# Decoder block with gated recurrence, masked attention, MLP and final norm

A Trainium2 kernel in raw Bass, and a series of changes to it. Each change is traced through the code, then its result is given.

Weights stream in by DMA as eight chunks per unit; ScalarE's `cast` rounds each chunk into `w_hi`, VectorE's `split` writes the remainder into `w_lo`, and TensorE multiplies both into alternating `acc` banks. Static loops and `Fori` loops step through the recurrent branch, its projection, attention, the merge, the output projection and an MLP. Most stages are ordered by counting semaphores such as `lo_ready`, `chunks_multiplied`, `acc_free` and `pe_turned`, whose awaited values come from unit, turn and column numbers. GpSimd builds constants, the `iota` distances and small recurrence terms, and VectorE turns the distances into `count` and `dist` for the attention heads. At the end `resid` is scaled by the final norm and stored in four column blocks.

## The inputs

The reference program's inputs, by name, type and shape:

~~~text
x: float32 [1, 256, 2048]
norm_mix_g: float32 [1, 2048]
w_in: float32 [1, 2048, 14336]
conv_w: float32 [1, 4, 2048]
conv_b: float32 [1, 2048]
lru_wa: float32 [1, 16, 128, 128]
lru_ba: float32 [1, 2048]
lru_wx: float32 [1, 16, 128, 128]
lru_bx: float32 [1, 2048]
lru_lambda: float32 [1, 2048]
w_proj_attn: float32 [1, 2048, 2048]
w_proj_lru: float32 [1, 2048, 2048]
w_out: float32 [1, 2048, 2048]
norm_mlp_g: float32 [1, 2048]
w_up: float32 [1, 2048, 8192]
w_down: float32 [1, 8192, 2048]
norm_final_g: float32 [2048]
~~~

## The kernel

This version passes the check below. Parts that the changes do not touch are left out, as marked.

~~~python
from contextlib import ExitStack
import concourse.bass as bass
from concourse import mybir
F32 = mybir.dt.float32
F32R = mybir.dt.float32r
I32 = mybir.dt.int32
ALU = mybir.AluOpType
ACT = mybir.ActivationFunctionType
AX_X = mybir.AxisListType.X
ds = bass.ds
P = 128
SEQ = 256
TB = SEQ // P
D = 2048
KT = D // P
NC = 512
COLS = D // NC
HC = NC // P
CHUNKS = 8
CK = KT // CHUNKS
RING = 4
AHEAD = RING
F = 4 * D
GROUPS = F // D
CONV_W = 4
PAD = CONV_W - 1
HEADS = 16
QK_SCALE = float(P) ** -0.5
LRU_C = 8.0
EPS = 1e-6
MASKED = -1e30
U_LRU = 0
U_PLRU = U_LRU + 3 * COLS
U_ATT = U_PLRU + COLS
U_PATT = U_ATT + 4 * COLS
U_OUT = U_PATT + COLS
U_MLP = U_OUT + COLS
T_X = 0
T_LRU = T_X + COLS
T_ATT = T_LRU + 2 * COLS
T_MERGE = T_ATT + 2 * COLS
T_H = T_MERGE + COLS
T_HID = T_H + COLS
SCRATCH = 3 * HC * SEQ + (HC + 2) * 3 * P
ROWS = ["conv0", "conv1", "conv2", "conv3", "norm_mlp_g", "conv_b", "lru_ba", "lru_bx", "lru_lambda"]
COL = {name: KT * n for n, name in enumerate(ROWS)}
SPLIT_CREDIT = CHUNKS
FREE = 1
class Chain:
    def __init__(self, eng, sem):
        self.eng, self.sem, self.n, self.offset = eng, sem, 0, 0
    def link(self, instruction):
        self.n += 1
        instruction.then_inc(self.sem, 1)
        self.eng.wait_ge(self.sem, self.n + self.offset)
    def enter(self, i, per):
        self.start, self.per, self.offset = self.n, per, i * per
    def leave(self, iterations):
        assert self.n - self.start == self.per, (self.n - self.start, self.per)
        self.n, self.offset = self.start + self.per * iterations, 0
def build(nc, x, norm_mix_g, w_in, conv_w, conv_b, lru_wa, lru_ba, lru_wx, lru_bx, lru_lambda,
          w_proj_attn, w_proj_lru, w_out, norm_mlp_g, w_up, w_down, norm_final_g, out):
    with ExitStack() as ctx:
        def sb(name, shape, dt=F32):
            return ctx.enter_context(nc.sbuf_tensor(name, shape, dt))
        def sem(name):
            return ctx.enter_context(nc.semaphore(name))
# ... lines 68 to 98 left out
        ROW = SEQ + 8
        xr_pad = scratch[:, 0:HC * ROW].rearrange("p (b t) -> p b t", b=HC)
        def lru_tile(n):
            a = HC * ROW + n * tile
            return scratch[:, a:a + tile].rearrange("p (b t) -> p b t", b=HC)
# ... lines 104 to 114 left out
        acc = [[ctx.enter_context(nc.psum_tensor(f"acc{p}{t}", [P, NC], F32)) for t in range(TB)] for p in range(2)]
        aux = [ctx.enter_context(nc.psum_tensor(f"aux{n}", [P, NC], F32)) for n in range(4)]
        mlp_gain = prm[:, COL["norm_mlp_g"]:COL["norm_mlp_g"] + KT]
        def head_bank(h):
            return aux[(2 + h) % 4]
# ... lines 120 to 123 left out
        gain_landed, gain_turned, gain_ready = sem("gain_landed"), sem("gain_turned"), sem("gain_ready")
        prm_landed, gf_landed, gate_w_landed, stored = sem("prm_landed"), sem("gf_landed"), sem("gate_w_landed"), sem("stored")
        id_zero, id_ready, iota_ready, slopes_ready, masks_ready = (
            sem(n) for n in ("id_zero", "id_ready", "iota_ready", "slopes_ready", "masks_ready"))
        prm_turned, prm_ready, abs_ready, exp_l_ready, lru_prm_ready = (
            sem(n) for n in ("prm_turned", "prm_ready", "abs_ready", "exp_l_ready", "lru_prm_ready"))
        squares_ready, var_ready, root_ready, rnorm_ready = (
            sem(n) for n in ("squares_ready", "var_ready", "root_ready", "rnorm_ready"))
        block_ready, pe_turned, turned_act, turned_dve = (sem(n) for n in ("block_ready", "pe_turned", "turned_act", "turned_dve"))
        conv_begun, xc_ready, gates_done, gates_read, r_ready, a_ready = (
            sem(n) for n in ("conv_begun", "xc_ready", "gates_done", "gates_read", "r_ready", "a_ready"))
        a_sq_ready, m2_ready, root_gelu, lru_y, lru_y_hi, lru_y_lo = (
            sem(n) for n in ("a_sq_ready", "m2_ready", "root_gelu", "lru_y", "lru_y_hi", "lru_y_lo"))
        scores_done, max_ready, exp_done, p_ready, pt_done, pt_read, pv_done, y_hi, y_lo = (
            sem(n) for n in ("scores_done", "max_ready", "exp_done", "p_ready", "pt_done", "pt_read", "pv_done", "y_hi", "y_lo"))
        final_ready = sem("final_ready")
        shares_ready = sem("shares_ready")
        dve_chain, pool_chain = sem("dve_chain"), sem("pool_chain")
        Q, K, V, XR, XG, GA, GL = (n * D for n in range(7))
        def value(unit, per_unit, add):
            base, i, per = unit
            return per_unit * base + add + i * (per_unit * per)
        def pair(unit):
            return unit[0] % 2
        def read_out(unit):
            base, i, per = unit
            assert per % 2 == 0
            return FREE + base // 2 + 1 + i * (per // 2)
        def mlp_groups(eng, group):
            group((U_MLP, 0, 0), T_HID, first=True)
            with eng.Fori(0, GROUPS - 2) as i:
                group((U_MLP + 2 * COLS, i, 2 * COLS), T_HID + COLS + i * COLS)
            group((U_MLP + 2 * COLS * (GROUPS - 1), 0, 0), T_HID + COLS * (GROUPS - 1), last=True)
        block = ctx.enter_context(nc.Block())
        @block.sync
        def _(sp):
            def load_unit(unit, w, row, col):
                for j in range(CHUNKS):
                    sp.wait_ge(lo_ready, value(unit, CHUNKS, j + 1))
                    src = w[ds(row + j * CK * P, CK * P), ds(col, NC)].rearrange("(k p) n -> p k n", p=P)
                    sp.dma_start(raw[:, j], src).then_inc(raw_landed[j], 16)
            xv = x[0].rearrange("(b p) n -> p b n", p=P)
            for c in range(COLS):
                sp.dma_start(resid[:, :, c * NC:(c + 1) * NC], xv[:, :, c * NC:(c + 1) * NC]).then_inc(x_landed[c], 16)
            with sp.Fori(0, COLS // 2) as i:
                for half in range(2):
                    for n, part in enumerate((XR, XG, GL)):
                        load_unit((U_LRU + 3 * half + n, i, 6), w_in[0], 0, part + half * NC + i * (2 * NC))
                        if half == 0 and n == 0:
                            sp.wait_ge(gates_done, FREE + i * (2 * HC))
                            for hh in range(2):
                                for g, w in enumerate((lru_wa, lru_wx)):
                                    src = w[0, ds(i * (2 * HC) + hh * HC, HC)].rearrange("b i j -> i b j")
                                    sp.dma_start(gate_w[:, hh, :, g, :], src).then_inc(gate_w_landed, 16)
            with sp.Fori(0, COLS // 2) as i:
                for n in range(2):
                    load_unit((U_PLRU + n, i, 2), w_proj_lru[0], 0, n * NC + i * (2 * NC))
            with sp.Fori(0, COLS) as i:
                for n, part in enumerate((Q, K, V, GA)):
                    load_unit((U_ATT + n, i, 4), w_in[0], 0, part + i * NC)
            for c in range(COLS):
                load_unit((U_PATT + c, 0, 0), w_proj_attn[0], 0, c * NC)
            for c in range(COLS):
                load_unit((U_OUT + c, 0, 0), w_out[0], 0, c * NC)
            sp.wait_ge(block_ready, COLS)
            sp.dma_start(merged[:, 0, :], norm_final_g.rearrange("(a n) -> a n", a=1).broadcast_to([P, D])).then_inc(gf_landed, 16)
            with sp.Fori(0, GROUPS) as i:
                for n in range(COLS):
                    load_unit((U_MLP + n, i, 2 * COLS), w_up[0], 0, n * NC + i * D)
                for n in range(COLS):
                    load_unit((U_MLP + COLS + n, i, 2 * COLS), w_down[0], i * D, n * NC)
            ov = out[0].rearrange("(b p) n -> p b n", p=P)
            for c in range(COLS):
                sp.wait_ge(final_ready, c + 1)
                sp.dma_start(ov[:, :, c * NC:(c + 1) * NC], resid[:, :, c * NC:(c + 1) * NC]).then_inc(stored, 16)
            sp.wait_ge(stored, 16 * COLS)
        @block.gpsimd
        def _(pool):
            for buffer_free in (gates_done, gates_read, lru_y_lo, scores_done, pv_done, m2_ready, pt_done, y_lo,
                                *acc_free[0], *acc_free[1]):
                pool.sem_inc(buffer_free, FREE)
            nc.gpsimd.memset(ident[:, :], 0.0).then_inc(id_zero, 1)
            pool.wait_ge(id_zero, 1)
            nc.gpsimd.affine_select(out=ident[:, :], in_=ident[:, :], compare_op=ALU.not_equal, fill=1.0,
                                    base=0, pattern=[[-1, P]], channel_multiplier=1).then_inc(id_ready, 1)
            pool.dma_start(prm_rows[0:CONV_W * KT, 0, :], conv_w[0].rearrange("w (k p) -> (w k) p", p=P)).then_inc(prm_landed, 16)
            for n, src in enumerate((norm_mlp_g, conv_b, lru_ba, lru_bx, lru_lambda)):
                r = (CONV_W + n) * KT
                pool.dma_start(prm_rows[r % P:r % P + KT, r // P, :],
                               src[0].rearrange("(k p) -> k p", p=P)).then_inc(prm_landed, 16)
            for h in range(HEADS):
                last = nc.gpsimd.memset(slopes[:, h:h + 1], 2.0 ** (-8.0 * (h + 1) / HEADS))
            last.then_inc(slopes_ready, 1)
            link = Chain(pool, pool_chain).link
            e, s, s2, p = (small[:, n, :] for n in (1, 2, 3, 4))
            pool.wait_ge(shares_ready, 1)
            link(nc.gpsimd.tensor_tensor(s, s, e, ALU.mult))
            link(nc.gpsimd.tensor_tensor(s2, s, s, ALU.mult))
            link(nc.gpsimd.tensor_scalar(p, s2, 1.0 / 15, 1.0 / 13, ALU.mult, ALU.add))
            for odd in (11, 9, 7, 5, 3, 1):
                link(nc.gpsimd.tensor_tensor(p, p, s2, ALU.mult))
                link(nc.gpsimd.tensor_scalar(p, p, 1.0 / odd, None, ALU.add))
            link(nc.gpsimd.tensor_tensor(p, p, s, ALU.mult))
            lam = prm[:, COL["lru_lambda"]:COL["lru_lambda"] + KT]
            link(nc.gpsimd.tensor_scalar(s, lam, -1.0, 0.0, ALU.mult, ALU.max))
            link(nc.gpsimd.tensor_scalar(p, p, 2.0, None, ALU.mult))
            link(nc.gpsimd.tensor_tensor(p, p, s, ALU.add))
            nc.gpsimd.tensor_scalar(c_sp[:, 0, :], p, -LRU_C, None, ALU.mult)
            nc.gpsimd.tensor_scalar(c_sp[:, 1, :], p, LRU_C, None, ALU.mult)
            nc.gpsimd.tensor_scalar(neg_ba[:, :], prm[:, COL["lru_ba"]:COL["lru_ba"] + KT], -1.0, None, ALU.mult)
            nc.gpsimd.tensor_scalar(half_bx[:, :], prm[:, COL["lru_bx"]:COL["lru_bx"] + KT], 0.5, None,
                                    ALU.mult).then_inc(lru_prm_ready, 1)
            with pool.Fori(0, COLS) as c:
                pool.wait_ge(a_ready, c + 1)
                nc.gpsimd.tensor_tensor(a_sq, aa, aa, ALU.mult).then_inc(a_sq_ready, 1)
            pool.wait_ge(lru_y_lo, FREE + COLS)
            for n, base in enumerate((0, P, 0)):
                nc.gpsimd.iota(dist_i[:, n * P:(n + 1) * P], pattern=[[-1, P]], base=base,
                               channel_multiplier=1).then_inc(iota_ready, 1)
        @block.tensor
        def _(pe):
            def chunks(unit, first, last, hi, lo):
                for j in range(first, last):
                    pe.wait_ge(lo_ready, value(unit, CHUNKS, j + 1 + SPLIT_CREDIT))
                    for b in range(TB):
                        if j == 0:
                            pe.wait_ge(acc_free[pair(unit)][b], read_out(unit) - 1)
                        for kk in range(CK):
                            k = j * CK + kk
# ... lines 253 to 259 left out
            def turn(number, src, dve_reads, bank0=0):
                for b in range(2):
                    if dve_reads is not None:
                        pe.wait_ge(turned_act, number * 2 + b - 1)
                        pe.wait_ge(turned_dve, dve_reads + b - 1)
                    for k in range(2):
                        for t in range(TB):
                            tr = nc.tensor.transpose(aux[bank0 + b][:, k * SEQ + t * P:k * SEQ + (t + 1) * P],
                                                     src[:, t, (2 * b + k) * P:(2 * b + k + 1) * P], ident[:, :])
                    tr.then_inc(pe_turned, 1)
            def block_turn(number, unit, dve_reads):
                for b in range(TB):
                    pe.wait_ge(acc_free[pair(unit)][b], read_out(unit))
                turn(number, block_n, dve_reads)
            A, B = (bufa_hi, bufa_lo), (bufb_hi, bufb_lo)
# ... lines 275 to 341 left out
                def turn_probs(h):
                    pe.wait_ge(p_ready, head + h + 1)
                    for n in range(3):
                        tr = nc.tensor.transpose(head_bank(h)[:, n * P:(n + 1) * P], pr[:, h, n * P:(n + 1) * P], ident[:, :])
                    tr.then_inc(pt_done, 1)
                def times_values(h):
                    pe.wait_ge(pt_read, head + h + 1)
                    for b in range(TB):
                        pe.wait_ge(acc_free[pair(v)][b], read_out(v))
                    dst = head_bank(h)
                    nc.tensor.matmul(dst[:, 0:SEQ], v_n[:, 0, h * P:(h + 1) * P], pr_t[:, h % 2, 0:2 * P], start=True,
                                     stop=False, skip_group_check=True)
                    nc.tensor.matmul(dst[:, P:SEQ], v_n[:, 1, h * P:(h + 1) * P], pr_t[:, h % 2, 2 * P:3 * P], start=False,
                                     stop=True, skip_group_check=True).then_inc(pv_done, 1)
# ... lines 356 to 432 left out
        def _(act):
            def cast(unit, first, last):
                for ch in range(first, last):
                    j = ch % CHUNKS
                    act.wait_ge(raw_landed[j], value(unit, 16, 16 * (ch // CHUNKS + 1)))
                    if ch >= RING:
                        act.wait_ge(chunks_multiplied, value(unit, CHUNKS, ch - RING + 1))
                    nc.scalar.activation(w_hi[:, j % RING], raw[:, j], ACT.Copy).then_inc(hi_ready, 1)
            def acc_done(unit):
                act.wait_ge(chunks_multiplied, value(unit, CHUNKS, CHUNKS))
            def block_out(unit, turn, factor):
                acc_done(unit)
                act.wait_ge(rnorm_ready, 1)
                act.wait_ge(pe_turned, turn * 2)
                nc.scalar.activation(block_n[:, 0, :], acc[pair(unit)][0][:, :], ACT.Copy,
                                     scale=rnorm[:, factor, 0:1]).then_inc(acc_free[pair(unit)][0], 1)
# ... lines 449 to 461 left out
            def turn_copy(turn, dst):
                act.wait_ge(pe_turned, turn * 2 + 1)
                nc.scalar.activation(dst[:, 0:2], aux[0][:, :].rearrange("p (k t) -> p k t", k=2), ACT.Copy).then_inc(turned_act, 2)
            def root(n):
                act.wait_ge(var_ready, n)
                nc.scalar.activation(rtmp[:, 1, :], rtmp[:, 0, :], ACT.Sqrt).then_inc(root_ready, 1)
# ... lines 468 to 480 left out
            with act.Fori(0, COLS // 2) as i:
                for half in range(2):
# ... lines 483 to 489 left out
                    cast(xg, 4, 5)
                    act.wait_ge(lru_y_lo, FREE + col)
                    turn_copy(turn, xr_pad[:, :, 8:ROW])
                    act.wait_ge(turned_act, turn * 2 + 2)
                    act.wait_ge(turned_dve, 2 * T_LRU + 2 + 2 * half + i * 4)
                    for b in range(HC):
                        last = nc.scalar.activation(xc[:, b, :], xr_pad[:, b, 8:ROW], ACT.Identity,
                                                    scale=prm[:, ds(COL["conv3"] + b + blk, 1)],
                                                    bias=prm[:, ds(COL["conv_b"] + b + blk, 1)])
                    last.then_inc(conv_begun, 1)
                    cast(xg, 5, 10)
                    act.wait_ge(lru_prm_ready, 1)
                    for b in range(HC):
                        act.wait_ge(gates_done, FREE + blk + b + 1)
                        nc.scalar.activation(rr[:, b, :], aux[2 + b % 2][:, 0:SEQ], ACT.Exp, scale=-1.0,
                                             bias=neg_ba[:, ds(blk + b, 1)])
                        nc.scalar.activation(ti[:, b, :], aux[2 + b % 2][:, SEQ:2 * SEQ], ACT.Tanh, scale=0.5,
                                             bias=half_bx[:, ds(blk + b, 1)]).then_inc(gates_read, 1)
                        if b == 1:
                            cast(xg, 10, 11)
# ... lines 510 to 512 left out
                    for b in range(HC):
                        act.wait_ge(r_ready, blk + b + 1)
                        nc.scalar.activation(aa[:, b, :], rr[:, b, :], ACT.Exp, scale=c_sp[:, 0, ds(blk + b, 1)])
                        last = nc.scalar.activation(rr[:, b, :], rr[:, b, :], ACT.Tanh, scale=c_sp[:, 1, ds(blk + b, 1)])
                    last.then_inc(a_ready, 1)
                    cast(gl, 6, 8)
                    act.wait_ge(m2_ready, FREE + col + 1)
                    nc.scalar.activation(rr, rr, ACT.Sqrt).then_inc(root_gelu, 1)
                    for b in range(2):
                        act.wait_ge(pe_turned, turn * 2 + 3 + b)
                        nc.scalar.activation(xc[:, 2 * b:2 * b + 2, :], aux[b][:, :].rearrange("p (k t) -> p k t", k=2),
                                             ACT.Gelu_apprx_tanh).then_inc(turned_act, 1)
                    cast(gl, 8, 11)
                    act.wait_ge(lru_y, col + 1)
                    nc.scalar.activation(bufb_hi[:, ds(blk, HC), :], ti, ACT.Copy).then_inc(lru_y_hi, 1)
                    acc_done(gl)
                    for b in range(TB):
                        nc.scalar.activation(merged[:, b, ds(half * NC + i * (2 * NC), NC)], acc[pair(gl)][b][:, :], ACT.Tanh,
                                             scale=rnorm[:, 2, b:b + 1]).then_inc(acc_free[pair(gl)][b], 1)
                    cast(gl, 11, 12)
            with act.Fori(0, COLS // 2) as i:
                for n in range(2):
                    cast((U_PLRU + n, i, 2), 4, 12)
            act.wait_ge(masks_ready, 1)
            with act.Fori(0, COLS) as i:
                q, k, v, ga = ((U_ATT + n, i, 4) for n in range(4))
                turn = T_ATT + i * 2
                head = i * HC
                def exps(h):
                    act.wait_ge(max_ready, head + h + 1)
                    nc.scalar.activation(pr[:, h, 0:P], pr[:, h, 0:P], ACT.Exp, bias=negmax[:, h, 0:1])
                    nc.scalar.activation(pr[:, h, P:3 * P], pr[:, h, P:3 * P], ACT.Exp,
                                         bias=negmax[:, h, 1:2]).then_inc(exp_done, 1)
                def probs_out(h):
                    act.wait_ge(pt_done, FREE + head + h + 1)
                    act.wait_ge(pv_done, FREE + head + max(h - 1, 0))
                    nc.scalar.activation(pr_t[:, h % 2, :], head_bank(h)[:, 0:3 * P], ACT.Copy).then_inc(pt_read, 1)
                def y_out(h):
                    act.wait_ge(pv_done, FREE + head + h + 1)
                    nc.scalar.activation(bufb_hi[:, ds(head + h, 1), :], head_bank(h)[:, 0:SEQ].rearrange("p (k t) -> p k t", k=1),
                                         ACT.Copy).then_inc(y_hi, 1)
                cast(q, 4, 11)
                block_out(q, turn, 1)
                cast(q, 11, 12)
                cast(k, 4, 5)
                act.wait_ge(scores_done, FREE + head)
                turn_copy(turn, q_t)
                cast(k, 5, 11)
                block_out(k, turn + 1, 0)
                cast(k, 11, 12)
                cast(v, 4, 5)
                turn_copy(turn + 1, k_t)
                cast(v, 5, 9)
                exps(0)
                cast(v, 9, 10)
                exps(1)
                cast(v, 10, 11)
                exps(2)
                acc_done(v)
                act.wait_ge(pv_done, FREE + head)
                nc.scalar.activation(v_n[:, 0, :], acc[pair(v)][0][:, :], ACT.Copy,
                                     scale=rnorm[:, 0, 0:1]).then_inc(acc_free[pair(v)][0], 1)
                cast(v, 11, 12)
                exps(3)
# ... lines 577 to 592 left out
                for b in range(TB):
                    nc.scalar.activation(gate_a[:, b, ds(i * NC, NC)], acc[pair(ga)][b][:, :], ACT.Tanh,
                                         scale=rnorm[:, 2, b:b + 1]).then_inc(acc_free[pair(ga)][b], 1)
                cast(ga, 11, 12)
            for c in range(COLS):
# ... lines 598 to 602 left out
            for c in range(COLS):
# ... lines 604 to 610 left out
                for b in range(TB):
                    act.wait_ge(acc_free[pair(unit)][b], read_out(unit))
                    nc.scalar.activation(block_n[:, b, :], resid[:, b, c * NC:(c + 1) * NC], ACT.Square,
                                         accum_out=sumsq[:, 1, b * COLS + c:b * COLS + c + 1]).then_inc(squares_ready, 1)
            def group(unit0, turn0, first=False, last=False):
                base, i, per = unit0
                for n in range(COLS):
# ... lines 618 to 626 left out
                    if first and n == 0:
                        act.wait_ge(rnorm_ready, 2)
                    act.wait_ge(pe_turned, turn0 * 2 + 2 * n)
                    for b in range(TB):
                        nc.scalar.activation(block_n[:, b, :], acc[pair(unit)][b][:, :], ACT.Relu,
                                             scale=rnorm[:, 3, b:b + 1]).then_inc(acc_free[pair(unit)][b], 1)
                    cast(unit, 11, 12)
                for n in range(COLS):
                    unit = (base + COLS + n, i, per)
                    cast(unit, 4, 5)
                    if n == 0:
                        turn_hi(turn0 + (COLS - 1), bufa_hi, HC * (COLS - 1))
                    cast(unit, 5, 8 if last and n == COLS - 1 else 12)
                    if last:
                        for b in range(TB):
                            act.wait_ge(acc_free[pair(unit)][b], read_out(unit))
                            nc.scalar.activation(block_n[:, b, :], resid[:, b, n * NC:(n + 1) * NC], ACT.Square,
                                                 accum_out=sumsq[:, 0, b * COLS + n:b * COLS + n + 1]).then_inc(squares_ready, 1)
            mlp_groups(act, group)
            root(3)
        @block.vector
        def _(dve):
            chain = Chain(dve, dve_chain)
            link = chain.link
            def split(unit, first, last):
                for ch in range(first, last):
                    j = ch % CHUNKS
                    dve.wait_ge(hi_ready, value(unit, CHUNKS, ch + 1))
                    nc.vector.tensor_tensor(w_lo[:, j % RING], raw[:, j], w_hi[:, j % RING].bitcast(F32),
                                            ALU.subtract).then_inc(lo_ready, 1)
            def acc_done(unit):
                dve.wait_ge(chunks_multiplied, value(unit, CHUNKS, CHUNKS))
            def block_out(unit, turn, factor):
                acc_done(unit)
                dve.wait_ge(pe_turned, turn * 2)
                nc.vector.tensor_scalar(block_n[:, 1, :], acc[pair(unit)][1][:, :], rnorm[:, factor, 1:2], None,
                                        ALU.mult).then_inc(acc_free[pair(unit)][1], 1)
            def turn_lo(turn, dst_lo, dst_hi, tile0, scale=1.0, gain=None, bank0=0):
                for b in range(2):
                    dve.wait_ge(turned_act, turn * 2 + b + 1)
# ... lines 667 to 671 left out
                    else:
                        for k in range(2):
                            n = tile0 + 2 * b + k
                            last = nc.vector.scalar_tensor_tensor(
                                out=dst_lo[:, n, :], in0=aux[bank0 + b][:, k * SEQ:(k + 1) * SEQ], scalar=gain[:, n:n + 1],
                                in1=dst_hi[:, n, :].bitcast(F32), op0=ALU.mult, op1=ALU.subtract)
                        last.then_inc(turned_dve, 1)
            def turn_copy(turn, dst):
                dve.wait_ge(pe_turned, turn * 2 + 2)
                nc.vector.tensor_copy(dst[:, 2:4], aux[1][:, :].rearrange("p (k t) -> p k t", k=2)).then_inc(turned_dve, 2)
            def variance(squares, total):
                dve.wait_ge(squares_ready, squares)
                link(nc.vector.tensor_reduce(rtmp[:, 0, :], total, AX_X, ALU.add))
                nc.vector.tensor_scalar(rtmp[:, 0, :], rtmp[:, 0, :], 1.0 / D, EPS, ALU.mult, ALU.add).then_inc(var_ready, 1)
            def rsqrt(n, dst):
                dve.wait_ge(root_ready, n)
                link(nc.vector.reciprocal(rtmp[:, 2, :], rtmp[:, 1, :]))
                link(nc.vector.tensor_tensor(rtmp[:, 2, :], rtmp[:, 0, :], rtmp[:, 2, :], ALU.mult))
                link(nc.vector.tensor_tensor(rtmp[:, 2, :], rtmp[:, 1, :], rtmp[:, 2, :], ALU.add))
                link(nc.vector.tensor_scalar(rtmp[:, 2, :], rtmp[:, 2, :], 0.5, None, ALU.mult))
                return nc.vector.reciprocal(dst, rtmp[:, 2, :])
            nc.vector.memset(rtmp[:, 3, :], 0.0).then_inc(lo_ready, SPLIT_CREDIT)
            dve.wait_ge(gain_turned, 1)
            nc.vector.tensor_copy(mix_gain[:, :], acc[1][0][:, 0:KT]).then_inc(gain_ready, 1)
            dve.wait_ge(gain_ready, 1)
            for c in range(COLS):
                turn_lo(T_X + c, bufa_lo, bufa_hi, HC * c, gain=mix_gain, bank0=2 * (c % 2))
                split((0, 0, 0), c, c + 1)
            dve.wait_ge(prm_turned, 1)
            nc.vector.tensor_copy(prm[:, :], acc[1][1][:, 0:len(ROWS) * KT]).then_inc(prm_ready, 1)
            variance(TB, sumsq[:, 0, 0:TB].rearrange("p (b c) -> p b c", c=1))
            dve.wait_ge(exp_l_ready, 1)
# ... lines 704 to 706 left out
            nc.vector.tensor_scalar(rnorm[:, 1, :], rnorm[:, 0, :], QK_SCALE, None, ALU.mult)
            nc.vector.tensor_scalar(rnorm[:, 2, :], rnorm[:, 0, :], 0.5, None, ALU.mult).then_inc(rnorm_ready, 1)
            with dve.Fori(0, COLS // 2) as i:
                chain.enter(i, 2 * 10)
                for half in range(2):
# ... lines 712 to 717 left out
                    split(xr, 11, 12)
                    dve.wait_ge(m2_ready, FREE + col)
                    link(nc.vector.memset(xr_pad[:, :, 8 - PAD:8], 0.0))
                    split(xg, 4, 5)
# ... lines 722 to 736 left out
                    for b in range(HC):
                        dve.wait_ge(gates_read, FREE + blk + b + 1)
                        link(nc.vector.tensor_scalar(rr[:, b, :], rr[:, b, :], 1.0, None, ALU.add))
                        nc.vector.reciprocal(rr[:, b, :], rr[:, b, :]).then_inc(r_ready, 1)
# ... lines 741 to 748 left out
                                                   op1=ALU.mult).then_inc(m2_ready, 1)
                    split(gl, 6, 9)
                    dve.wait_ge(root_gelu, col + 1)
                    link(nc.vector.scalar_tensor_tensor(out=ti, in0=ti, scalar=0.5, in1=rr, op0=ALU.mult, op1=ALU.mult))
                    for b in range(HC):
                        last = nc.vector.tensor_tensor_scan(rr[:, b, :], aa[:, b, :], ti[:, b, :], 0.0, ALU.mult, ALU.add)
                    link(last)
                    dve.wait_ge(turned_act, turn * 2 + 4)
                    nc.vector.tensor_tensor(ti, rr, xc, ALU.mult).then_inc(lru_y, 1)
                    split(gl, 9, 11)
                    dve.wait_ge(lru_y_hi, col + 1)
                    nc.vector.tensor_tensor(bufb_lo[:, ds(blk, HC), :], ti, bufb_hi[:, ds(blk, HC), :].bitcast(F32),
                                            ALU.subtract).then_inc(lru_y_lo, 1)
                    split(gl, 11, 12)
                chain.leave(COLS // 2)
            dve.wait_ge(iota_ready, 3)
            link(nc.vector.tensor_scalar(bits_i, dist_i, 3, None, ALU.bitwise_and))
            link(nc.vector.tensor_scalar(mask_a, bits_i, 0.0, None, ALU.is_equal))
            link(nc.vector.tensor_scalar(bits_i, dist_i, 15, None, ALU.bitwise_and))
            link(nc.vector.tensor_scalar(mask_b, bits_i, 0.0, None, ALU.is_equal))
            link(nc.vector.tensor_tensor(mask_a, mask_a, mask_b, ALU.add))
            link(nc.vector.tensor_copy(mask_c, dist_i))
            link(nc.vector.tensor_scalar(mask_b, mask_c, float(P), None, ALU.is_le))
            link(nc.vector.tensor_tensor(mask_a, mask_a, mask_b, ALU.add))
            link(nc.vector.tensor_scalar(mask_b, mask_c, 0.0, None, ALU.is_ge))
            link(nc.vector.tensor_tensor(count[:, :], mask_a, mask_b, ALU.mult))
            link(nc.vector.tensor_scalar(mask_b, count[:, :], 0.0, MASKED, ALU.is_equal, ALU.mult))
            nc.vector.tensor_tensor(dist[:, :], mask_b, mask_c, ALU.subtract).then_inc(masks_ready, 1)
            for b in range(TB):
                dve.wait_ge(acc_free[1][b], FREE + U_PLRU // 2)
            with dve.Fori(0, COLS // 2) as i:
                for n in range(2):
                    unit = (U_PLRU + n, i, 2)
                    split(unit, 4, 11)
                    acc_done(unit)
                    for b in range(TB):
                        part = merged[:, b, ds(n * NC + i * (2 * NC), NC)]
                        nc.vector.scalar_tensor_tensor(out=part, in0=part, scalar=1.0, in1=acc[pair(unit)][b][:, :],
                                                       op0=ALU.add, op1=ALU.mult).then_inc(acc_free[pair(unit)][b], 1)
                    split(unit, 11, 12)
            dve.wait_ge(slopes_ready, 1)
            dve.wait_ge(masks_ready, 1)
            with dve.Fori(0, COLS) as i:
                chain.enter(i, HC * 4)
                q, k, v, ga = ((U_ATT + n, i, 4) for n in range(4))
                turn = T_ATT + i * 2
                head = i * HC
                def bias_and_max(h):
                    dve.wait_ge(scores_done, FREE + head + h + 1)
                    dve.wait_ge(pt_done, FREE + head)
                    link(nc.vector.scalar_tensor_tensor(out=pr[:, h, :], in0=dist[:, :], scalar=slopes[:, ds(head + h, 1)],
                                                        in1=head_bank(h)[:, 0:3 * P], op0=ALU.mult, op1=ALU.add))
                    nc.vector.tensor_reduce(negmax[:, h, 0:1], pr[:, h, 0:P], AX_X, ALU.max)
                    link(nc.vector.tensor_reduce(negmax[:, h, 1:2], pr[:, h, P:3 * P], AX_X, ALU.max))
                    nc.vector.tensor_scalar(negmax[:, h, :], negmax[:, h, :], -1.0, None, ALU.mult).then_inc(max_ready, 1)
                def normalise(h):
                    dve.wait_ge(exp_done, head + h + 1)
                    for n, (lo, hi) in enumerate(((0, P), (P, 3 * P))):
                        last = nc.vector.scalar_tensor_tensor(out=pr[:, h, lo:hi], in0=pr[:, h, lo:hi], scalar=1.0,
                                                              in1=count[:, lo:hi], op0=ALU.mult, op1=ALU.mult,
                                                              accum_out=denom[:, h, n:n + 1])
                    link(last)
                    link(nc.vector.reciprocal(rdenom[:, h, :], denom[:, h, :]))
                    nc.vector.tensor_scalar(pr[:, h, 0:P], pr[:, h, 0:P], rdenom[:, h, 0:1], None, ALU.mult)
                    nc.vector.tensor_scalar(pr[:, h, P:3 * P], pr[:, h, P:3 * P], rdenom[:, h, 1:2], None,
                                            ALU.mult).then_inc(p_ready, 1)
                def y_rest(h):
                    dve.wait_ge(y_hi, head + h + 1)
                    nc.vector.tensor_tensor(bufb_lo[:, ds(head + h, 1), :], head_bank(h)[:, 0:SEQ].rearrange("p (k t) -> p k t", k=1),
                                            bufb_hi[:, ds(head + h, 1), :].bitcast(F32), ALU.subtract).then_inc(y_lo, 1)
                split(q, 4, 11)
                block_out(q, turn, 1)
                split(q, 11, 12)
                split(k, 4, 5)
                dve.wait_ge(scores_done, FREE + head)
                turn_copy(turn, q_t)
                split(k, 5, 11)
# ... lines 826 to 839 left out
                acc_done(v)
                dve.wait_ge(pv_done, FREE + head)
                nc.vector.tensor_scalar(v_n[:, 1, :], acc[pair(v)][1][:, :], rnorm[:, 0, 1:2], None,
                                        ALU.mult).then_inc(acc_free[pair(v)][1], 1)
                split(v, 11, 12)
                normalise(2)
# ... lines 846 to 859 left out
            for c in range(COLS):
# ... lines 861 to 867 left out
                for b in range(TB):
                    nc.vector.scalar_tensor_tensor(out=block_n[:, b, :], in0=gate_a[:, b, c * NC:(c + 1) * NC], scalar=1.0,
                                                   in1=acc[pair(unit)][b][:, :], op0=ALU.add,
                                                   op1=ALU.mult).then_inc(acc_free[pair(unit)][b], 1)
                for b in range(TB):
                    dve.wait_ge(acc_free[pair(unit)][b], read_out(unit))
                    last = nc.vector.tensor_tensor(block_n[:, b, :], block_n[:, b, :], merged[:, b, c * NC:(c + 1) * NC], ALU.add)
                last.then_inc(block_ready, 1)
                split(unit, 11, 12)
            def add_to_resid(unit, n):
                acc_done(unit)
                for b in range(TB):
                    part = resid[:, b, n * NC:(n + 1) * NC]
                    nc.vector.tensor_tensor(part, part, acc[pair(unit)][b][:, :], ALU.add).then_inc(acc_free[pair(unit)][b], 1)
            for c in range(COLS):
                unit = (U_OUT + c, 0, 0)
# ... lines 884 to 890 left out
                split(unit, 11, 12)
            def group(unit0, turn0, first=False, last=False):
                base, i, per = unit0
                for n in range(COLS):
# ... lines 895 to 899 left out
                    elif first:
                        turn_lo(T_HID - 1, bufb_lo, bufb_hi, HC * (COLS - 1), gain=mlp_gain)
                        variance(TB + TB * COLS, sumsq[:, 1, :].rearrange("p (b c) -> p b c", c=COLS))
                        split(unit, 5, 8)
                        rsqrt(2, rnorm[:, 3, :]).then_inc(rnorm_ready, 1)
                        split(unit, 8, 11)
                    else:
                        split(unit, 5, 11)
                    for b in range(TB):
                        dve.wait_ge(acc_free[pair(unit)][b], read_out(unit))
                        last_sq = nc.vector.tensor_tensor(block_n[:, b, :], block_n[:, b, :], block_n[:, b, :], ALU.mult)
                    last_sq.then_inc(block_ready, 1)
                    split(unit, 11, 12)
                for n in range(COLS):
                    unit = (base + COLS + n, i, per)
                    split(unit, 4, 5)
                    if n == 0:
                        turn_lo(turn0 + (COLS - 1), bufa_lo, bufa_hi, HC * (COLS - 1))
                    ends = last and n == COLS - 1
                    split(unit, 5, 8 if ends else 11)
                    add_to_resid(unit, n)
                    if not ends:
                        split(unit, 11, 12)
            mlp_groups(dve, group)
            variance(TB + 2 * TB * COLS, sumsq[:, 0, :].rearrange("p (b c) -> p b c", c=COLS))
            link(rsqrt(3, rnorm[:, 4, :]))
            dve.wait_ge(gf_landed, 16)
            for c in range(COLS):
                for b in range(TB):
                    part = resid[:, b, c * NC:(c + 1) * NC]
                    fin = nc.vector.scalar_tensor_tensor(out=part, in0=part, scalar=rnorm[:, 4, b:b + 1],
                                                         in1=merged[:, 0, c * NC:(c + 1) * NC], op0=ALU.mult, op1=ALU.mult)
                fin.then_inc(final_ready, 1)
_INS = ["x", "norm_mix_g", "w_in", "conv_w", "conv_b", "lru_wa", "lru_ba", "lru_wx", "lru_bx", "lru_lambda",
        "w_proj_attn", "w_proj_lru", "w_out", "norm_mlp_g", "w_up", "w_down", "norm_final_g"]
def kernel(**inputs):
    import numpy as _np
    import concourse.bacc as _bacc
    from concourse.bass_utils import run_bass_kernel_spmd as _run
    nc = _bacc.Bacc("TRN2", target_bir_lowering=False, num_devices=1)
    arrays, args = {}, []
    for name in _INS:
        a = _np.ascontiguousarray(inputs[name])
        arrays[f"in_{name}"] = a
        args.append(nc.dram_tensor(f"in_{name}", a.shape, mybir.dt.from_np(a.dtype), kind="ExternalInput").ap())
    args.append(nc.dram_tensor("out", (1, SEQ, D), F32, kind="ExternalOutput").ap())
    build(nc, *args)
    r = _run(nc, [arrays], core_ids=[0])
    return r.results[0]["out"]
~~~

## The check

Each version is built for the chip and then run in the instruction-level simulator with its race detector on. The run must end, and the outputs must be finite and agree with the reference within bounds. A version can fail by a data race (a PSUM bank conflict among them), a semaphore race, a deadlock, NaN or inf, wrong values, a read of memory that it has not written, or a refusal by the build. The simulator fills memory that was never written with NaN and refuses most reads of bytes that still belong to an earlier tile.

## Change 1, to the kernel above

~~~diff
--- before.py
+++ after.py
@@ -19,7 +19,6 @@
 CHUNKS = 8
 CK = KT // CHUNKS
 RING = 4
-AHEAD = RING
 F = 4 * D
 GROUPS = F // D
 CONV_W = 4
@@ -136,7 +135,7 @@
             sem(n) for n in ("a_sq_ready", "m2_ready", "root_gelu", "lru_y", "lru_y_hi", "lru_y_lo"))
         scores_done, max_ready, exp_done, p_ready, pt_done, pt_read, pv_done, y_hi, y_lo = (
             sem(n) for n in ("scores_done", "max_ready", "exp_done", "p_ready", "pt_done", "pt_read", "pv_done", "y_hi", "y_lo"))
-        final_ready = sem("final_ready")
+        gained, final_act, final_dve = sem("gained"), sem("final_act"), sem("final_dve")
         shares_ready = sem("shares_ready")
         dve_chain, pool_chain = sem("dve_chain"), sem("pool_chain")
         Q, K, V, XR, XG, GA, GL = (n * D for n in range(7))
@@ -194,7 +193,8 @@
                     load_unit((U_MLP + COLS + n, i, 2 * COLS), w_down[0], i * D, n * NC)
             ov = out[0].rearrange("(b p) n -> p b n", p=P)
             for c in range(COLS):
-                sp.wait_ge(final_ready, c + 1)
+                sp.wait_ge(final_act, c + 1)
+                sp.wait_ge(final_dve, c + 1)
                 sp.dma_start(ov[:, :, c * NC:(c + 1) * NC], resid[:, :, c * NC:(c + 1) * NC]).then_inc(stored, 16)
             sp.wait_ge(stored, 16 * COLS)
         @block.gpsimd
@@ -555,6 +555,7 @@
                 block_out(q, turn, 1)
                 cast(q, 11, 12)
                 cast(k, 4, 5)
+                act.wait_ge(masks_ready, 1)
                 act.wait_ge(scores_done, FREE + head)
                 turn_copy(turn, q_t)
                 cast(k, 5, 11)
@@ -644,6 +645,11 @@
                                                  accum_out=sumsq[:, 0, b * COLS + n:b * COLS + n + 1]).then_inc(squares_ready, 1)
             mlp_groups(act, group)
             root(3)
+            act.wait_ge(rnorm_ready, 3)
+            act.wait_ge(gained, COLS)
+            for c in range(COLS):
+                part = resid[:, 0, c * NC:(c + 1) * NC]
+                nc.scalar.activation(part, part, ACT.Copy, scale=rnorm[:, 4, 0:1]).then_inc(final_act, 1)
         @block.vector
         def _(dve):
             chain = Chain(dve, dve_chain)
@@ -761,6 +767,18 @@
                                             ALU.subtract).then_inc(lru_y_lo, 1)
                     split(gl, 11, 12)
                 chain.leave(COLS // 2)
+            for b in range(TB):
+                dve.wait_ge(acc_free[1][b], FREE + U_PLRU // 2)
+            with dve.Fori(0, COLS // 2) as i:
+                for n in range(2):
+                    unit = (U_PLRU + n, i, 2)
+                    split(unit, 4, 11)
+                    acc_done(unit)
+                    for b in range(TB):
+                        part = merged[:, b, ds(n * NC + i * (2 * NC), NC)]
+                        nc.vector.scalar_tensor_tensor(out=part, in0=part, scalar=1.0, in1=acc[pair(unit)][b][:, :],
+                                                       op0=ALU.add, op1=ALU.mult).then_inc(acc_free[pair(unit)][b], 1)
+                    split(unit, 11, 12)
             dve.wait_ge(iota_ready, 3)
             link(nc.vector.tensor_scalar(bits_i, dist_i, 3, None, ALU.bitwise_and))
             link(nc.vector.tensor_scalar(mask_a, bits_i, 0.0, None, ALU.is_equal))
@@ -774,18 +792,6 @@
             link(nc.vector.tensor_tensor(count[:, :], mask_a, mask_b, ALU.mult))
             link(nc.vector.tensor_scalar(mask_b, count[:, :], 0.0, MASKED, ALU.is_equal, ALU.mult))
             nc.vector.tensor_tensor(dist[:, :], mask_b, mask_c, ALU.subtract).then_inc(masks_ready, 1)
-            for b in range(TB):
-                dve.wait_ge(acc_free[1][b], FREE + U_PLRU // 2)
-            with dve.Fori(0, COLS // 2) as i:
-                for n in range(2):
-                    unit = (U_PLRU + n, i, 2)
-                    split(unit, 4, 11)
-                    acc_done(unit)
-                    for b in range(TB):
-                        part = merged[:, b, ds(n * NC + i * (2 * NC), NC)]
-                        nc.vector.scalar_tensor_tensor(out=part, in0=part, scalar=1.0, in1=acc[pair(unit)][b][:, :],
-                                                       op0=ALU.add, op1=ALU.mult).then_inc(acc_free[pair(unit)][b], 1)
-                    split(unit, 11, 12)
             dve.wait_ge(slopes_ready, 1)
             dve.wait_ge(masks_ready, 1)
             with dve.Fori(0, COLS) as i:
@@ -920,16 +926,21 @@
                     add_to_resid(unit, n)
                     if not ends:
                         split(unit, 11, 12)
+                    if last:
+                        dve.wait_ge(gf_landed, 16)
+                        for b in range(TB):
+                            dve.wait_ge(squares_ready, TB * (1 + COLS + n) + b + 1)
+                            part = resid[:, b, n * NC:(n + 1) * NC]
+                            last_gain = nc.vector.tensor_tensor(part, part, merged[:, 0, n * NC:(n + 1) * NC], ALU.mult)
+                        last_gain.then_inc(gained, 1)
             mlp_groups(dve, group)
             variance(TB + 2 * TB * COLS, sumsq[:, 0, :].rearrange("p (b c) -> p b c", c=COLS))
-            link(rsqrt(3, rnorm[:, 4, :]))
-            dve.wait_ge(gf_landed, 16)
-            for c in range(COLS):
-                for b in range(TB):
-                    part = resid[:, b, c * NC:(c + 1) * NC]
-                    fin = nc.vector.scalar_tensor_tensor(out=part, in0=part, scalar=rnorm[:, 4, b:b + 1],
-                                                         in1=merged[:, 0, c * NC:(c + 1) * NC], op0=ALU.mult, op1=ALU.mult)
-                fin.then_inc(final_ready, 1)
+            rsqrt(3, rnorm[:, 4, :]).then_inc(rnorm_ready, 1)
+            dve.wait_ge(rnorm_ready, 3)
+            dve.wait_ge(gained, COLS)
+            for c in range(COLS):
+                part = resid[:, 1, c * NC:(c + 1) * NC]
+                nc.vector.tensor_scalar(part, part, rnorm[:, 4, 1:2], None, ALU.mult).then_inc(final_dve, 1)
 _INS = ["x", "norm_mix_g", "w_in", "conv_w", "conv_b", "lru_wa", "lru_ba", "lru_wx", "lru_bx", "lru_lambda",
         "w_proj_attn", "w_proj_lru", "w_out", "norm_mlp_g", "w_up", "w_down", "norm_final_g"]
 def kernel(**inputs):
~~~

The change moves mask building after the `U_PLRU` loop on VectorE, adds a `masks_ready` wait before ScalarE's `q_t` copy, and splits the final scaling between ScalarE and VectorE after an earlier gain multiply. Two things are to be checked: whether each gain multiply into `resid` follows the `ACT.Square` read of that part, and whether each output store waits for both halves through `final_act` and `final_dve`.

The `variance` calls wait for `squares_ready` at 2, 10 and 18, so ten increments precede the last `group`. There ScalarE squares part (n, b) in that order, which brings the count to 10 + 2n + b + 1. VectorE waits for `TB * (1 + COLS + n) + b + 1`, the same number, before it overwrites that part. The Trainium skill's PSUM page calls ScalarE's and VectorE's queues strict FIFO, so the count covers that very read. Each Square waits for `read_out(unit)`, which VectorE's `add_to_resid` raises earlier, and the cast behind `split(unit, 11, 12)` precedes the Square, so neither engine blocks the other.

ScalarE scales `resid[:, 0, ...]` with four increments of `final_act`; VectorE scales `resid[:, 1, ...]` with four of `final_dve`. Both first wait for `rnorm_ready` at 3, whose third increment is on `rsqrt(3, rnorm[:, 4, :])`, and for `gained` at 4, one per column block. With `TB` = 2 these are all the rows, and store c waits for c + 1 on both semaphores. The moved mask code is held too: VectorE's loop now ahead of it writes `w_lo` and `merged`, ScalarE's `act.wait_ge(masks_ready, 1)` still stands before its attention loop, and the `U_PLRU` casts that VectorE's loop needs stand before that wait.

Verdict: it passes the check.

Result: the version passed the check.

## Change 2, on top of change 1

~~~diff
--- before.py
+++ after.py
@@ -533,7 +533,6 @@
             with act.Fori(0, COLS // 2) as i:
                 for n in range(2):
                     cast((U_PLRU + n, i, 2), 4, 12)
-            act.wait_ge(masks_ready, 1)
             with act.Fori(0, COLS) as i:
                 q, k, v, ga = ((U_ATT + n, i, 4) for n in range(4))
                 turn = T_ATT + i * 2
~~~

The change deletes ScalarE's `masks_ready` wait before the attention loop and keeps the one inside it, ahead of `turn_copy(turn, q_t)`. Two things are to be checked: whether ScalarE's work before the inner wait, `cast` and `block_out`, touches no bytes that the mask instructions use, and whether VectorE can reach its `masks_ready` increment without ScalarE work that stands after the inner wait.

Ahead of the inner wait `cast` writes `w_hi`, the weight ring, which no mask instruction names. `block_out(q, turn, 1)` writes `block_n` after `acc_done(q)`, a wait for `chunks_multiplied` at 8 × 17 = 136. That includes q's chunk 7, which TensorE starts only with `lo_ready` at 8 × 16 + 7 + 1 + 8 = 144. The splits before the mask code bring `lo_ready` to 140, credit of 8 included. The rest come from `split(q, 4, 11)`, behind `dve.wait_ge(masks_ready, 1)`. So even the `block_n` write follows the masks, and `q_t` follows the inner wait.

VectorE's last split before the masks is chunk 11 of unit 15, which needs `hi_ready` at 8 × 15 + 12 = 132. ScalarE's `cast((U_PLRU + n, i, 2), 4, 12)` supplies it before the attention loop. The mask code then needs `iota_ready` at 3, which GpSimd raises after `lru_y_lo` reaches `FREE + COLS`, and VectorE's own `link` waits. Nothing behind ScalarE's inner wait is required, so `masks_ready` reaches 1 and the wait opens.

Verdict: it passes the check.

Result: the version passed the check.

## Change 3, on top of change 2

~~~diff
--- before.py
+++ after.py
@@ -554,7 +554,6 @@
                 block_out(q, turn, 1)
                 cast(q, 11, 12)
                 cast(k, 4, 5)
-                act.wait_ge(masks_ready, 1)
                 act.wait_ge(scores_done, FREE + head)
                 turn_copy(turn, q_t)
                 cast(k, 5, 11)
~~~

The change deletes ScalarE's remaining wait on `masks_ready`, the one ahead of `turn_copy(turn, q_t)` in the attention loop. Two things are to be checked: whether the `pe_turned` wait inside `turn_copy` orders ScalarE's write of `q_t` after VectorE's mask instructions, by way of `acc_free` and `block_out`, and whether ScalarE's earlier writes in the loop avoid bytes still holding `dist_i` or the mask temporaries.

At i = 0 the turn is `T_ATT` = 12, and `turn_copy` waits for `pe_turned` at 25. Each turn adds two, so turns 0 to 11 give 24 and the next comes from q's block. `block_turn` first waits for `acc_free[pair(unit)][b]` at `read_out(unit)` = 1 + 8 + 1 = 10 for both b. For b = 1 the credit and the eight even units 0 to 14 give 9. The tenth increment is on VectorE's `block_out(q, turn, 1)`, behind `dve.wait_ge(masks_ready, 1)`. ScalarE's write of `q_t` therefore follows every mask instruction, and its later writes follow in its stream.

Before `turn_copy`, ScalarE writes `w_hi` and `block_n[:, 0, :]`. `w_hi` is the weight ring that TensorE consumes; no mask instruction names it. The `block_n` write waits in `acc_done(q)` for `chunks_multiplied` at 136, which covers q's chunk 7. TensorE starts that chunk with `lo_ready` at 144, while splits before the masks reach only 140. The missing four come from `split(q, 4, 11)`, after the same VectorE wait. No early write can meet live mask bytes.

Verdict: it passes the check.

Result: the version passed the check.
